# A change to a kernel

A Trainium2 kernel in Tile. Each change is traced through the code before it is run; then its result is given, and at the end why.

## The inputs

From the reference program:

~~~python
D_MODEL = 1024
BATCH = 1
SEQ = 256
DEPTH = 2
N_MIXERS = 2
EPS = 1e-6
LRU_WIDTH = 1280
LRU_BLOCKS = 10
LRU_BLOCK_W = LRU_WIDTH // LRU_BLOCKS
LRU_CONV = 4
LRU_C = 8.0
N_HEADS = 16
HEAD_DIM = 64
N_KV = 4
GROUP = N_HEADS // N_KV
N_BRANCH = 3
CMP_BLOCK = 32
CMP_STRIDE = 16
CMP_HIDDEN = 256
SEL_BLOCK = 64
N_SELECT = 8
WINDOW = 512
Q_BLOCK = 64
FORCED_BONUS = 1e4
NEG = -1e30
Q_COLS = N_HEADS * HEAD_DIM
KV_COLS = 2 * N_KV * HEAD_DIM
NSA_IN = Q_COLS + N_BRANCH * KV_COLS + N_BRANCH * N_HEADS
D_FF = 3072
FFN_CONV = 3
GRID_W = 64
CTX_LEN = 256
CONV_W = 512
CONV_K = 31
NA_HEADS = 8
NA_W = NA_HEADS * HEAD_DIM
NA_KH_MAX = 8
NA_KW = 16
NA_QCW = 16
NA_KCW = 32
NA_NCB = GRID_W // NA_QCW
GQA_Q_HEADS = 8
GQA_KV_HEADS = 2
GQA_Q_W = GQA_Q_HEADS * HEAD_DIM
GQA_KV_W = GQA_KV_HEADS * HEAD_DIM
Q_BLOCK_2 = 128
FFN_HIDDEN = ((8 * D_MODEL + 767) // 768) * 256
ROPE_THETA = 10000.0
NEG_2 = -1e30
IN_WIDTH = sum(IN_SPLITS)
_drawn_inputs = setup_inputs
def setup_inputs(seed=0):
    out = dict(first_inputs(seed))
    for name, value in second_inputs(seed + 1).items():
        if name != "x":
            out[name + "_2"] = value
    return out
def setup_inputs(seed=0):
    import zlib
    import numpy as np
    out = dict(_drawn_inputs(seed))
    spreads = {}
    factors = {'lru_gate_b': 3.116,
     'nsa_cmp_b1': 8.0,
     'ffn_conv_b': 3.666,
     'b_mod_2': 4.288,
     'norm1_g_2': 6.2,
     'norm2_g_2': 2.696,
     'conv_b_2': 8.0,
     'conv_ln_g_2': 6.082,
     'conv_ln_b_2': 8.0,
     'na_rpb_2': 8.0,
     'q_norm_g_2': 8.0,
     'k_norm_g_2': 8.0}
    for name, (base, spread) in spreads.items():
        noise = np.random.default_rng([zlib.crc32(name.encode()), seed]).standard_normal(out[name].shape)
        drawn = base * np.exp(spread * noise) if base else spread * noise
        out[name] = __import__('jax').numpy.asarray(drawn.astype(out[name].dtype))
    for name, factor in factors.items():
        out[name] = (out[name] * factor).astype(out[name].dtype)
    return out
~~~

## The kernel

This version passes the check below. Parts that the changes do not touch are left out, as marked.

~~~python
import numpy as np
import concourse.bass as bass
import concourse.tile as tile
from concourse import mybir
F32 = mybir.dt.float32
F32R = mybir.dt.float32r
AF = mybir.ActivationFunctionType
ALU = mybir.AluOpType
PSUM = bass.MemoryType.PSUM
EPS = 1e-6
NEG = -1e30
T = 256
NH = 16
SLOPES = [2.0 ** (-8.0 * (i + 1) / NH) for i in range(NH)]
# ... lines 15 to 32 left out
def head_order():
    return [((2 * p + hf) * 4 + r) for p in range(2) for r in range(4) for hf in range(2)]
def constants():
# ... lines 36 to 50 left out
    qs = np.zeros((128, 8), np.float32)
    ho = head_order()
    for i in range(8):
        for hf in range(2):
# ... lines 55 to 65 left out
    tt = np.arange(256)
# ... lines 67 to 69 left out
        hf, w = dd // 32, dd % 32
# ... lines 71 to 94 left out
def pack(inp):
# ... lines 96 to 168 left out
    for l in range(2):
        w = g["w_in_2"][l]
        a, nq_, nk_, nv, gq_, gk_, gv, gt = 0, 1024, 1536, 2048, 2560, 3072, 3200, 3328
        tiles = tcols(gk_, 1)
# ... lines 173 to 185 left out
        br = np.stack([g["w_conv_out_2"][l], g["w_na_out_2"][l], g["w_gqa_out_2"][l][gro]])
# ... lines 187 to 192 left out
def build(tc, A, out, stop=99):
# ... lines 194 to 196 left out
    copy = nc.scalar.copy
    mm = nc.tensor.matmul
    tt = nc.vector.tensor_tensor
    stt = nc.vector.scalar_tensor_tensor
    ts = nc.vector.tensor_scalar
    AX = mybir.AxisListType.X
    def pool(name, bufs=1, side="left", **kw):
        return tc.tile_pool(name=name, bufs=bufs, side=side, reuse_waits="tile", **kw)
    with ExitStack() as es:
        cp = es.enter_context(pool("cp"))
        wp = es.enter_context(pool("wp"))
        sp = es.enter_context(pool("sp"))
# ... lines 209 to 217 left out
        def V(name, i, n=1):
            o = VEC[name][0] + i
            return vec[:, o:o + n]
# ... lines 221 to 228 left out
        def wtile(ap, w=1024):
            raw = wp.tile([128, 1024], F32, name="raw", tag="raw", bufs=3)
            nc.sync.dma_start(raw[:, :w], ap)
            h = wp.tile([128, 1024], F32R, name="wh", tag="wh", bufs=4)
            l = wp.tile([128, 1024], F32R, name="wl", tag="wl", bufs=4)
            copy(h[:, :w], raw[:, :w])
            tt(l[:, :w], raw[:, :w], h[:, :w].bitcast(F32), op=ALU.subtract)
            return h[:, :w], l[:, :w]
        def mview(ch, k):
            return [c.rearrange("p (k c) -> p k c", k=k) for c in ch]
        def mtile(ap):
            return mview(wtile(ap), 8)
        def mm3(ps, w, xx, start, stop):
# ... lines 242 to 247 stand in the diff
        def bc(ap, n):
            return ap.unsqueeze(1).to_broadcast([ap.shape[0], n, ap.shape[1]])
        def v2(ps):
            return ps.rearrange("p (a t) -> p a t", a=2)
        def rsqrt_small(pl, src, n, scale, nm):
            r = pl.tile([128, n], F32, name=nm, bufs=2)
            v = pl.tile([128, n], F32, name=nm + "v", bufs=2)
            t = pl.tile([128, n], F32, name=nm + "t", bufs=2)
            act(r, src, AF.Sqrt, scale=scale, bias=epst)
            ts(v, src, scale, EPS, op0=ALU.mult, op1=ALU.add)
            nc.vector.reciprocal(r, r)
            tt(t, r, r, op=ALU.mult)
            tt(t, t, v, op=ALU.mult)
            ts(t, t, -0.5, 1.5, op0=ALU.mult, op1=ALU.add)
            tt(r, r, t, op=ALU.mult)
            return r
        def col_sums(ps, o, src, first, last, ncols=T):
            for t in range(ncols // 128):
                mm(ps[:, o + 2 * t:o + 2 * t + 2], src[:, 128 * t:128 * t + 128], one2, start=first and t == 0,
                   stop=last, skip_group_check=True)
        def spread(ps, r, c0, ntok, first=True):
            for t in range(ntok):
                mm(ps[:, 128 * t:128 * t + 128], r[:, c0 + 2 * t:c0 + 2 * t + 1].to_broadcast([128, 128]), ident,
                   start=first and t == 0, stop=True, skip_group_check=True)
# ... lines 272 to 274 left out
        def mm_ps(nm="mm"):
            return pmm.tile([128, 512], F32, name=nm, tag="mm", bufs=3)
        def ac_ps(nm="ac"):
            return pmm.tile([128, 512], F32, name=nm, tag="ac", bufs=4)
        xgh = p1.tile([128, 8, T], F32R, name="xgh")
        xgl = p1.tile([128, 8, T], F32R, name="xgl")
        xs = (xgh, xgl)
        class Norm:
            def __init__(self, gname, gi):
                self.g, self.gi = gname, gi
                self.ps = mm_ps("nps")
            def pair(self, i):
                for k in (2 * i, 2 * i + 1):
                    g = V(self.g, self.gi + k)
                    act(xgh[:, k], x[:, k], AF.Identity, scale=g)
                    stt(xgl[:, k], x[:, k], g, xgh[:, k].bitcast(F32), op0=ALU.mult, op1=ALU.subtract)
                sq = sp.tile([128, 2, T], F32, name="sq", bufs=2)
# ... lines 292 to 302 left out
        def out_proj(acc, ws, ys, first, last, on_pair=None):
# ... lines 304 to 324 left out
        def modulation():
# ... lines 326 to 333 left out
            def steps(l):
                for g in range(3):
# ... lines 336 to 345 left out
                    pt = pmm.tile([128, 512], F32, name="gm", tag="gm", bufs=1)
# ... lines 347 to 355 left out
        with pool("lru") as lp:
# ... lines 357 to 399 left out
            def gate_w(i):
                n = 1024 if i < 2 else 512
                raw = wp.tile([128, 1024], F32, name="raw", tag="raw", bufs=3)
# ... lines 403 to 459 left out
            for j in range(5):
# ... lines 461 to 463 left out
                ws = [wtile(A["lru_out"][2 * j + kk]) for kk in range(2)]
# ... lines 465 to 474 left out
        def conv_ffn(l, nm, next_norm):
            with pool(f"ffn{l}") as fp:
# ... lines 477 to 483 left out
                for j in range(13):
                    cur = None
                    if j < 12:
                        pab = []
                        for h in range(2):
                            ps = mm_ps("pab")
                            for i in range(2):
                                proj(ps[:, i * T:i * T + T], mtile(A[f"ffn_in{l}"][4 * j + 2 * h + i]), xs, first=i == 0)
                            pab.append(ps)
                        ap = apads[j % 2]
                        tt(ap[:, :, 2:258], v2(pab[0]), bc(nm.rstd, 2), op=ALU.mult)
                        cv = fp.tile([128, 2, T], F32, name="cv", bufs=2)
                        for i in range(2):
                            f = 2 * j + i
                            act(cv[:, i], ap[:, i, 2:258], AF.Identity, scale=V("ffn_cw", 72 * l + 48 + f),
                                bias=V("ffn_cb", 24 * l + f))
                            for k in range(2):
                                stt(cv[:, i], ap[:, i, k:k + T], V("ffn_cw", 72 * l + 24 * k + f), cv[:, i],
                                    op0=ALU.mult, op1=ALU.add)
                        act(cv, cv, AF.Gelu_apprx_tanh)
                        tt(cv, cv, bc(nm.rstd, 2), op=ALU.mult)
                        tt(cv, v2(pab[1]), cv, op=ALU.mult)
                        fh = fp.tile([128, 2, T], F32R, name="fh", bufs=2)
                        fl = fp.tile([128, 2, T], F32R, name="fl", bufs=2)
                        copy(fh, cv)
                        tt(fl, cv, fh.bitcast(F32), op=ALU.subtract)
                        cur = (fh, fl)
                    if prev is not None:
                        ws = [wtile(A[f"ffn_out{l}"][2 * (j - 1) + kk]) for kk in range(2)]
                        if j == 12:
                            nxt = next_norm()
                        out_proj(acc, ws, [[a[:, kk] for a in prev] for kk in range(2)], j == 1, j == 12,
                                 nxt and nxt.pair)
                    prev = cur
                nxt.finish()
            return nxt
        nm = conv_ffn(0, nm, lambda: Norm("nsa_g", 0))
        if stop == 2:
            return finish()
        with pool("nsa") as np_, ExitStack() as ph:
            px = ph.enter_context(pool("nsx"))
            rtok = nm.tok
            hrtok = np_.tile([128, 4], F32, name="hrtok")
            ts(hrtok, rtok, 0.5, None, op0=ALU.mult)
            w2 = np_.tile([128, 256], F32, name="w2")
            b1t = np_.tile([1, 512], F32, name="b1t")
            on64 = np_.tile([1, 64], F32, name="on64")
# ... lines 531 to 540 stand in the diff
            nc.gpsimd.memset(blk, 0.0)
            hz = px.tile([128, 2, 2, 4, 32], F32, name="hz")
            nc.gpsimd.memset(hz, 0.0)
            def in_pair(t0):
                ps = mm_ps()
                for i in range(2):
                    proj(ps[:, i * T:i * T + T], mtile(A["nsa_in"][t0 + i]), xs, first=i == 0)
                return ps
            for kv in range(2):
                ps = in_pair(2 * kv)
                st = px.tile([128, 2, T], F32, name="st", bufs=2)
                tt(st, v2(ps), bc(nm.rstd, 2), op=ALU.mult)
                bk = px.tile([128, 2, 2, T], F32, name=f"bk{kv}")
                for hf in range(2):
                    src = st[hf * 64:hf * 64 + 64]
# ... lines 556 to 558 left out
                pos = V("cmp_pos", 16 * kv, 16)
                dst = blk[:, kv].rearrange("p j (g c) -> p j g c", g=4)
                for hf in range(2):
                    pp = pos[:, 8 * hf:8 * hf + 8].unsqueeze(2).unsqueeze(3).to_broadcast([128, 8, 4, 15])
                    tt(dst[:, 8 * hf:8 * hf + 8, :, 0:15], v[:, :, :, hf:hf + 15, 0], pp, op=ALU.add)
            ph_ps = ac_ps("ph")
            def compress_part(q):
                w1 = []
                for kv in range(2):
                    raw = px.tile([128, 1024], F32, name="w1r", bufs=3)
                    nc.sync.dma_start(raw, A["cmp_w1"][kv, q])
                    w1.append(raw.rearrange("p (j c) -> p j c", j=4))
                for j in range(4):
                    for kv in range(2):
                        mm(ph_ps[kv * 64:kv * 64 + 64, 0:T], blk[:, kv, 4 * q + j], w1[kv][:, j],
                           start=q == 0 and j == 0, stop=False, skip_group_check=True)
            def keys(br):
# ... lines 576 to 585 stand in the diff
                pv = [mm_ps(f"pv{q}") for q in range(2)]
                for k0, nk in ((0, 3), (3, 3), (6, 2)):
                    ch = mview(wtile(A["nsa_v"][br, :, 280 * k0:280 * (k0 + nk)], 280 * nk), nk)
                    for q in range(2):
                        n = slice(q * 128, q * 128 + 128)
                        for k in range(nk):
                            kk = k0 + k
                            mm(pv[q][:, :280], xgh[:, kk, n], ch[0][:, k], start=kk == 0, stop=False)
                            mm(pv[q][:, :280], xgh[:, kk, n], ch[1][:, k], start=False, stop=False)
                            mm(pv[q][:, :280], xgl[:, kk, n], ch[0][:, k], start=False, stop=kk == 7)
                for q in range(2):
                    act(vs[:, q, br], pv[q][:, 0:T], AF.Identity, scale=rtok[:, 2 * q:2 * q + 1])
                    act(gts[:, q, 24 * br:24 * br + 24], pv[q][:, T:280], AF.Tanh, scale=hrtok[:, 2 * q:2 * q + 1])
            qf = np_.tile([128, 8, T], F32, name="qf")
            qh = np_.tile([128, 8, T], F32R, name="qh")
            ql = np_.tile([128, 8, T], F32R, name="ql")
            def queries(j):
                ps = in_pair(8 + 2 * j)
                for i in range(2):
                    m = 2 * j + i
                    stt(qf[:, m], ps[:, i * T:i * T + T], C("qsc", m, m + 1), nm.rstd, op0=ALU.mult, op1=ALU.mult)
                s = slice(2 * j, 2 * j + 2)
                copy(qh[:, s], qf[:, s])
                tt(ql[:, s], qf[:, s], qh[:, s].bitcast(F32), op=ALU.subtract)
# ... lines 610 to 621 left out
            ts(gts, gts, 1.0, 0.5, op0=ALU.add, op1=ALU.mult)
            for kv in range(2):
                mm(ph_ps[kv * 64:kv * 64 + 64, 0:T], on64, b1t[:, kv * T:kv * T + T],
                   start=False, stop=True, skip_group_check=True)
            hid = px.tile([128, T], F32, name="hid")
            act(hid, ph_ps[:, 0:T], AF.Gelu_apprx_tanh)
            pt = ac_ps("pt")
# ... lines 629 to 642 left out
            for hf in range(2):
                r = slice(hf * 64, hf * 64 + 64)
                nc.vector.tensor_copy(kcz[r, :, hf * 16:hf * 16 + 16], pkv[r, :, hf])
            vc = np_.tile([128, 2, 64], F32, name="vc")
            pvc = ac_ps("pvc")
            for p in range(2):
                for i in range(2):
                    mm(pvc[:, p * 64:p * 64 + 64], hz[:, i, p].rearrange("p a b -> p (a b)"),
                       w2[:, 128 + i * 64:192 + i * 64], start=i == 0, stop=i == 1)
            copy(vc, pvc[:, 0:128].rearrange("p (a b) -> p a b", a=2))
# ... lines 653 to 657 left out
            def cmp_attention(p):
                hs = slice(8 * p, 8 * p + 8)
                for q in range(2):
                    psc = ac_ps("psc")
                    for i in range(4):
                        mm(psc[:, 32 * i:32 * i + 32], qf[:, 4 * p + i, q * 128:q * 128 + 128], kcz[:, p],
                           start=True, stop=True)
                    sc = pa_.tile([128, 8, 16], F32, name="sc", bufs=2)
                    tt(sc, psc[:, 0:128].rearrange("p (h c) -> p h c", h=8),
                       bc(C("cmpd", 16 * q, 16 * q + 16), 8), op=ALU.add)
                    tt(sc, sc, C("slp", 8 * p, 8 * p + 8).unsqueeze(2).to_broadcast([128, 8, 16]), op=ALU.mult)
                    mx = pa_.tile([128, 8], F32, name="cmx", bufs=2)
                    nc.vector.tensor_reduce(mx, sc, axis=AX, op=ALU.max)
                    tt(sc, sc, mx.unsqueeze(2).to_broadcast([128, 8, 16]), op=ALU.subtract)
                    act(sc, sc, AF.Exp)
                    nc.vector.tensor_reduce(mx, sc, axis=AX, op=ALU.add)
                    nc.vector.reciprocal(mx, mx)
                    tt(mx, mx, gts[:, q, hs], op=ALU.mult)
                    tt(sc, sc, bc(C("cmpm", 16 * q, 16 * q + 16), 8), op=ALU.mult)
                    tt(pcz[:, q, p, :, 0:16], sc, mx.unsqueeze(2).to_broadcast([128, 8, 16]), op=ALU.mult)
                    ptc = ac_ps("ptc")
                    for i in range(2):
                        nc.tensor.transpose(ptc[:, 128 * i:128 * i + 128],
                                            pcz[:, q, p, 4 * i:4 * i + 4].rearrange("p a b -> p (a b)"), ident)
                    copy(pct[:, 2 * p:2 * p + 2, q * 128:q * 128 + 128], ptc[:, 0:256].rearrange("p (a b) -> p a b", a=2))
            dist = C("dist")
            qs = (qh, ql)
# ... lines 685 to 698 stand in the diff
                ls = pa_.tile([128, 2, 2, 2], F32, name="ls", bufs=3)
                for hf in range(2):
                    sl = SLOPES[head_order()[2 * i + hf]]
                    for br in range(2):
                        nc.vector.tensor_tensor_reduce(
                            p0[:, hf, br], s0[:, hf * 256 + br * 128:hf * 256 + br * 128 + 128], dist[:, 128:256],
                            sl, -3e38, op0=ALU.add, op1=ALU.max, accum_out=mx[:, hf, 0, br:br + 1])
                        nc.vector.tensor_tensor_reduce(
                            p1_[:, hf, br], s1[hf][:, br * T:br * T + T], dist,
                            sl, -3e38, op0=ALU.add, op1=ALU.max, accum_out=mx[:, hf, 1, br:br + 1])
                ts(mx, mx, -1.0, None, op0=ALU.mult)
                for hf in range(2):
                    for br in range(2):
                        act(p0[:, hf, br], p0[:, hf, br], AF.Exp, bias=mx[:, hf, 0, br:br + 1],
                            accum_out=ls[:, hf, 0, br:br + 1])
                        act(p1_[:, hf, br], p1_[:, hf, br], AF.Exp, bias=mx[:, hf, 1, br:br + 1],
                            accum_out=ls[:, hf, 1, br:br + 1])
                nc.vector.reciprocal(ls, ls)
                gv = gts.rearrange("p q (b h) -> p q b h", b=3)[:, :, 1:3, 2 * i:2 * i + 2]
                tt(ls, ls, gv.rearrange("p q b h -> p h q b"), op=ALU.mult)
                tt(p0, p0, ls[:, :, 0].unsqueeze(3).to_broadcast([128, 2, 2, 128]), op=ALU.mult)
                for hf in range(2):
                    tt(p1_[:, hf], p1_[:, hf], ls[:, hf, 1].unsqueeze(2).to_broadcast([128, 2, T]), op=ALU.mult)
                pta = pa_.tile([128, 2, 2, T], F32, name="pta", bufs=2)
                ptb = pa_.tile([128, 2, 2, 128], F32, name="ptb", bufs=2)
                tb = ac_ps("tb")
                for hf in range(2):
                    ta = ac_ps("ta")
                    for br in range(2):
                        nc.tensor.transpose(ta[:, br * T:br * T + 128], p0[:, hf, br], ident)
                        nc.tensor.transpose(ta[:, br * T + 128:br * T + T], p1_[:, hf, br, 0:128], ident)
                        nc.tensor.transpose(tb[:, hf * 256 + br * 128:hf * 256 + br * 128 + 128],
                                            p1_[:, hf, br, 128:256], ident)
                    copy(pta[:, hf], v2(ta))
                copy(ptb, tb.rearrange("p (a b t) -> p a b t", a=2, b=2))
                po = ac_ps("po")
                for kt in range(2):
                    for br in range(2):
                        for hf in range(2):
                            c = slice((2 * p + hf) * 64, (2 * p + hf) * 64 + 64)
                            n = slice(128 * kt, T)
                            mm(po[hf * 64:hf * 64 + 64, n], vs[:, kt, br, c], (ptb if kt else pta)[:, hf, br],
                               start=kt == 0 and br == 0, stop=False, skip_group_check=True)
                for hf in range(2):
                    r0 = 32 * (2 * (i % 2) + hf)
                    mm(po[hf * 64:hf * 64 + 64, 0:T], vc[r0:r0 + 32, p], pct[r0:r0 + 32, i // 2],
                       start=False, stop=True, skip_group_check=True)
                copy(qh[:, i], po[:, 0:T])
                tt(ql[:, i], po[:, 0:T], qh[:, i].bitcast(F32), op=ALU.subtract)
# ... lines 748 to 752 left out
            for j in range(4):
                ws = [wtile(A["nsa_out"][2 * j + kk]) for kk in range(2)]
# ... lines 755 to 772 left out
                t = sp.tile([128, T], F32, name="nt", bufs=2)
# ... lines 774 to 776 left out
        class Stats:
# ... lines 778 to 780 left out
            def tile(self, k):
                sq = sp.tile([128, 2, T], F32, name="sq", bufs=2)[:, 0]
                act(sq, self.src[:, k], AF.Square)
                col_sums(self.ps, 0, sq, k == 0, k == 7)
# ... lines 785 to 788 left out
        class FinalNorm:
            def __init__(self):
                self.ps = mm_ps("fps")
            def pair(self, i):
                for k in (2 * i, 2 * i + 1):
                    g = V("fin_g", k)
                    sq = sp.tile([128, 2, T], F32, name="sq", bufs=2)
                    s1, s2 = sq[:, 0], sq[:, 1]
# ... lines 797 to 811 left out
        with pool("cx0", side="right") as c0:
            cx = c0.tile([128, 8, T], F32, name="cx0")
            nc.sync.dma_start(cx, A["ctxT"])
            st = Stats(cx, ac_ps)
            for k in range(8):
                st.tile(k)
# ... lines 818 to 821 left out
        def mm_ps(nm="mm"):
            turn[0] += 1
            if turn[0] % 4 == 0:
                return pmm.tile([128, 512], F32, name=nm, tag="gm", bufs=1)
            return pmm.tile([128, 512], F32, name=nm, tag="mm", bufs=3)
# ... lines 827 to 830 left out
        def out_group(aps, ys, l, gate, streams, N, last):
            stats = {}
            nk = len(ys)
# ... lines 834 to 846 left out
            ws = [mview(wtile(a), nk) for a in aps]
# ... lines 848 to 861 left out
        def modulation_rows(gd, l):
            sc = []
            for s in range(2):
                cb = gd.tile([128, 1024], F32, name=f"cb{s}")
# ... lines 866 to 882 left out
        def layer(l):
            nq = 2 if l == 0 else 1
            NQ = nq * T
# ... lines 886 to 889 left out
            v3 = lambda a: a.rearrange("p (s t) -> p s t", s=nq)
            e_tg, e_of, e_la, e_oh = ExitStack(), ExitStack(), ExitStack(), ExitStack()
            tgp = e_tg.enter_context(pool(f"tg{l}", side="right"))
            ofp = e_of.enter_context(pool(f"of{l}"))
            of = [ofp.tile([128, 4, NQ], F32, name=f"of{b}") for b in range(3)]
            la = e_la.enter_context(pool(f"la{l}"))
            y = of[0]
            cwh = la.tile([128, 124], F32, name="cwh")
            ts(cwh, V("cw", 124 * l, 124), 0.5, None, op0=ALU.mult)
            pk = ac_ps("gk")
# ... lines 900 to 902 left out
            pv = [mm_ps(f"pv{q}") for q in range(4)]
            def v_mm(pv, qs_, chs):
                for q in qs_:
                    n = slice(q * 128, q * 128 + 128)
                    for (k0, nk), c in zip(V_PIECES, chs):
                        for k in range(nk):
                            kk = k0 + k
                            mm(pv[q][:, :320], hh[:, kk, n], c[0][:, k], start=kk == 0, stop=False)
                            mm(pv[q][:, :320], hh[:, kk, n], c[1][:, k], start=False, stop=False)
                            mm(pv[q][:, :320], hl[:, kk, n], c[0][:, k], start=False, stop=kk == 7)
            proj(pk[:, T:512], ch, hs, n=slice(T, 512))
            v_mm(pv, (2, 3), vch)
            proj(pk[:, 0:T], ch, hs, n=slice(0, T), first=False)
            v_mm(pv, (0, 1), vch)
            for q in (2, 3, 0, 1):
                copy(vv[:, q, 0:320], pv[q][:, 0:320])
            with pool(f"gq{l}") as gp:
                raw = gp.tile([128, 5, 512], F32, name="raw5")
                pss = ac_ps("pss")
                first = [True]
                def head_sums(i, n, ps):
                    copy(raw[:, i, 0:n], ps[:, 0:n])
                    sq = gp.tile([128, 512], F32, name="hsq", bufs=1)
                    act(sq[:, 0:n], ps[:, 0:n], AF.Square)
                    for t in range(n // 128):
                        o = 8 * i + 2 * t
                        mm(pss[:, o:o + 2], sq[:, 128 * t:128 * t + 128], C("bones"), start=first[0], stop=True,
                           skip_group_check=True)
                        first[0] = False
                head_sums(0, 512, pk)
                for i in range(1, 5):
# ... lines 934 to 944 stand in the diff
                    rq = sp.tile([128, 40], F32, name="rq0")
                    r_ = rsqrt_small(sp, pss[:, 0:8], 8, 1.0 / 64, "rk")
                    nc.vector.tensor_copy(rq[:, 0:8], r_)
                    r_ = rsqrt_small(sp, pss[:, 8:40].rearrange("p (i t) -> p i t", i=4)[:, :, 0:4], 16, 1.0 / 64, "rq")
                    nc.vector.tensor_copy(rq[:, 8:40].rearrange("p (i t) -> p i t", i=4)[:, :, 0:4],
                                          r_.rearrange("p (i t) -> p i t", i=4))
                def head_norm(i):
                    n = 512 if i == 0 else NQ
                    rw = raw[:, i, 0:n]
                    pb = ac_ps("hn")
                    for t in range(n // 128):
                        o = 8 * i + 2 * t
                        for hf in range(2):
                            mm(pb[hf * 64:hf * 64 + 64, 128 * t:128 * t + 128],
                               rq[:, o + hf:o + hf + 1].to_broadcast([128, 64]), ident,
                               start=t == 0, stop=True, skip_group_check=True)
                    stt(rw, rw, V("kn", l) if i == 0 else qg8, pb[:, 0:n], op0=ALU.mult, op1=ALU.mult)
                    pr = ac_ps("pr")
                    mm(pr[:, 0:T], C("rotm"), raw[:, i, 0:T], start=True, stop=True)
                    t = gp.tile([128, 512], F32, name="hsq", bufs=1)
                    tt(t[:, 0:T], pr[:, 0:T], C("sin"), op=ALU.mult)
# ... lines 966 to 975 stand in the diff
                pv = [mm_ps(f"pv{q}") for q in range(4)]
                v_mm(pv, range(4), vch)
                for q in range(4):
                    copy(vv[:, q, 320:640], pv[q][:, 0:320])
                ups = []
                for c in range(4):
                    u = la.tile([128, nq, 286], F32, name=f"up{c}")
                    nc.gpsimd.memset(u, 0.0)
                    ups.append(u)
                    pa = tile_proj(5 + 2 * c, NQ, mm_ps("ca"))
                    pb = tile_proj(6 + 2 * c, NQ, mm_ps("cb"))
                    th = la.tile([128, 512], F32, name="pp", bufs=3)
                    act(th[:, 0:NQ], pb[:, 0:NQ], AF.Tanh, scale=0.5)
                    stt(u[:, :, 15:15 + T], v3(th[:, 0:NQ]), 1.0, v3(pa[:, 0:NQ]), op0=ALU.add, op1=ALU.mult)
                tgs = {}
                def gate(m, b):
                    if (m, b) in tgs:
                        return
                    ps = tile_proj(21 + 3 * m + b, NQ, mm_ps("pg"))
                    t = tgp.tile([128, NQ], F32, name="tg", bufs=6 if nq == 2 else 12)
                    act(t, ps[:, 0:NQ], AF.Tanh, scale=0.5)
                    tgs[m, b] = t
                fill = [(m, b) for m in range(4) for b in range(3)][:6 if nq == 2 else 12]
                def filler(n):
# ... lines 1000 to 1016 stand in the diff
                                    nc.vector.tensor_tensor_reduce(
                                        p[:, 0:T], s[:, 0:T], bias[:, q, hf], 1.0, -3e38,
                                        op0=ALU.add, op1=ALU.max, accum_out=sm[:, 0:1])
                                    nc.vector.tensor_reduce(sm[:, 1:2], s[:, T:512], axis=AX, op=ALU.max)
                                    ts(sm[:, 2:3], sm[:, 0:1], sm[:, 1:2], -1.0, op0=ALU.max, op1=ALU.mult)
                                    act(p[:, 0:T], p[:, 0:T], AF.Exp, bias=sm[:, 2:3], accum_out=sm[:, 3:4])
                                    act(p[:, T:512], s[:, T:512], AF.Exp, bias=sm[:, 2:3], accum_out=sm[:, 4:5])
                                    tt(sm[:, 5:6], sm[:, 3:4], sm[:, 4:5], op=ALU.add)
                                else:
                                    nc.vector.tensor_reduce(sm[:, 1:2], s[:, 0:nk], axis=AX, op=ALU.max)
# ... lines 1027 to 1039 stand in the diff
                            for hf in range(2):
                                c = vcols[hf]
                                mm(po[hf * 64:hf * 64 + 64, 0:T], vv[:, k, c:c + 64], pts[hf][:, k - k0],
                                   start=k == k0, stop=k == 3, skip_group_check=True)
                        copy(o[:, st * T:st * T + T], po[:, 0:T])
                for i in range(4):
                    qh = gp.tile([128, NQ], F32R, name="gqh", bufs=1)
# ... lines 1047 to 1070 stand in the diff
                    act(qh, ps[:, 0:NQ], AF.Copy, scale=0.125)
                    stt(ql, ps[:, 0:NQ], 0.125, qh.bitcast(F32), op0=ALU.mult, op1=ALU.subtract)
                    return qh, ql
                nxt = na_proj(0)
                for i in range(4):
                    bias = gp.tile([128, 2, 2, T], F32, name="rpb", bufs=1)
                    nc.sync.dma_start(bias, A["rpb"][l, i])
                    cur = nxt
# ... lines 1079 to 1120 stand in the diff
            ol = [ohp.tile([128, 4, NQ], F32R, name=f"ol{b}") for b in range(3)]
            for b in (2, 1, 0):
                for c in range(4):
                    copy(oh[b][:, c], of[b][:, c])
                    tt(ol[b][:, c], of[b][:, c], oh[b][:, c].bitcast(F32), op=ALU.subtract)
            e_of.close()
            nonlocal cxp
            if l == 0:
                cxp = es.enter_context(pool("cx"))
                cxt = cxp.tile([128, 8, T], F32, name="cx")
                nc.sync.dma_start(cxt, A["ctxT"])
                streams[1:] = [cxt]
            sts = streams[:nq]
            with pool(f"mg{l}") as mp:
                for grp in range(2):
                    ys = []
                    for pr in (2 * grp, 2 * grp + 1):
                        ym = mp.tile([128, 2, NQ], F32, name="ym", bufs=1)
                        for b in (2, 1, 0):
                            w = mview(wtile(A[f"w_br{l}"][pr, b]), 4)
                            for mi in range(2):
                                gate(2 * pr + mi, b)
                                tg = tgs[2 * pr + mi, b]
                                pb = ac_ps("pb")
                                for k in range(4):
                                    mm3(pb[:, 0:NQ], [c[:, k, mi * 128:mi * 128 + 128] for c in w],
                                        (oh[b][:, k], ol[b][:, k]), k == 0, k == 3)
                                if b == 2:
                                    stt(ym[:, mi], tg, 1.0, pb[:, 0:NQ], op0=ALU.add, op1=ALU.mult)
                                else:
                                    stt(tg, tg, 1.0, pb[:, 0:NQ], op0=ALU.add, op1=ALU.mult)
                                    tt(ym[:, mi], ym[:, mi], tg, op=ALU.add)
                        yh = mp.tile([128, 2, NQ], F32R, name="yh", bufs=2)
                        yl = mp.tile([128, 2, NQ], F32R, name="yl", bufs=2)
                        act(yh, ym, AF.Copy, scale=0.5)
                        stt(yl, ym, 0.5, yh.bitcast(F32), op0=ALU.mult, op1=ALU.subtract)
                        ys += [(yh[:, i], yl[:, i]) for i in range(2)]
                    st = out_group([A[f"w_out{l}"][4 * grp + k] for k in range(4)], ys, l, 16, sts, NQ, grp == 1)
            e_oh.close()
            e_tg.close()
            with pool(f"gd{l}") as gd, pool(f"ff{l}") as fp:
# ... lines 1162 to 1165 left out
                for nf in (4, 4, 4, 4, 2, 4):
# ... lines 1167 to 1189 left out
                    st = out_group(aps, [(gh[:, k], gl[:, k]) for k in range(nf)], l, 40, sts, NQ, f0 == 22)
            return st
        streams = [x]
        st = layer(0)
# ... lines 1194 to 1199 left out
        st = layer(1)
# ... lines 1201 to 1205 left out
def kernel(**inputs):
# ... lines 1207 to 1211 left out
    for name, a in d.items():
        a = np.ascontiguousarray(a)
        arrays[f"in_{name}"] = a
        A[name] = nc.dram_tensor(f"in_{name}", a.shape, mybir.dt.from_np(a.dtype), kind="ExternalInput").ap()
# ... lines 1216 to 1221 left out
~~~

## The check

Each version is built for the chip and then run in the instruction-level simulator with its race detector on. The run must end, and the outputs must be finite and agree with the reference within bounds. A version can fail by a data race, a semaphore race, a deadlock, NaN or inf, wrong values, a read of memory that it has not written, or a refusal by the build. The simulator fills memory that was never written with NaN and refuses most reads of bytes that still belong to an earlier tile. Tile gives a tile its slot at its first write; tiles of one tag take their slots in the order in which the code first writes them, while other ready work may be reordered; a deadlock over slots is found when the kernel is built. The race detector takes semaphore waits and drains, with what follows from them, as order. Queue order serves between TensorE's matmuls and transposes, except in the row-tile case below; on another engine it does not order a compute instruction's write after an earlier compute instruction's read, whatever the distance. It also counts as data races, when nothing orders them, two engines on one PSUM bank and 32-partition quadrant, reads included; two matmuls from different row tiles of one tiling mode into one bank and quadrant; and two Pool instructions in which different Q7 cores both read or both write the same 16 partitions, the cores being counted from each operand's start partition. A wait on an engine's compute instruction covers its earlier compute instructions. Most reads of SBUF or PSUM bytes last written under another tensor's name are refused, padding included.

## Change 1, to the kernel above

~~~diff
--- before.py
+++ after.py
@@ -242,6 +242,11 @@
             mm(ps, w[0], xx[0], start=start, stop=False, skip_group_check=True)
             mm(ps, w[0], xx[1], start=False, stop=False, skip_group_check=True)
             mm(ps, w[1], xx[0], start=False, stop=stop, skip_group_check=True)
+        def mm3_halves(pss, ws, xs):
+            for j, (a, b) in enumerate(((0, 0), (0, 1), (1, 0))):
+                for hf in range(2):
+                    r = slice(hf * 64, hf * 64 + 64)
+                    mm(pss[hf], ws[a][r], xs[b][r], start=j == 0, stop=j == 2, skip_group_check=True)
         def proj(ps, ch, xs, n=slice(0, T), first=True):
             for k in range(8):
                 mm3(ps, [c[:, k] for c in ch], [a[:, k, n] for a in xs], first and k == 0, k == 7)
@@ -531,10 +536,8 @@
             nc.sync.dma_start(w2, A["cmp_w2"])
             nc.sync.dma_start(b1t, A["cmp_b1"])
             nc.gpsimd.memset(on64, 1.0)
-            kzh = np_.tile([128, 4, 2, T], F32R, name="kzh")
-            kzl = np_.tile([128, 4, 2, T], F32R, name="kzl")
-            nc.gpsimd.memset(kzh.bitcast(F32), 0.0)
-            nc.gpsimd.memset(kzl.bitcast(F32), 0.0)
+            kzh = np_.tile([128, 2, 2, T], F32R, name="kzh")
+            kzl = np_.tile([128, 2, 2, T], F32R, name="kzl")
             kcz = np_.tile([128, 2, 32], F32, name="kcz")
             nc.gpsimd.memset(kcz, 0.0)
             blk = px.tile([128, 2, 16, 64], F32, name="blk")
@@ -576,10 +579,8 @@
                 ps = in_pair(4 + 2 * br)
                 kf = px.tile([128, 2, T], F32, name="kf")
                 tt(kf, v2(ps), bc(nm.rstd, 2), op=ALU.mult)
-                for hf in range(2):
-                    r = slice(hf * 64, hf * 64 + 64)
-                    copy(kzh[r, hf::2, br], kf[r])
-                    tt(kzl[r, hf::2, br], kf[r], kzh[r, hf::2, br].bitcast(F32), op=ALU.subtract)
+                copy(kzh[:, :, br], kf)
+                tt(kzl[:, :, br], kf, kzh[:, :, br].bitcast(F32), op=ALU.subtract)
             vs = np_.tile([128, 2, 2, T], F32, name="vs")
             gts = np_.tile([128, 2, 48], F32, name="gts")
             def values(br):
@@ -685,14 +686,13 @@
             def attention(i):
                 p = i // 4
                 s0 = mm_ps("s0")
-                s1 = []
+                s1 = [mm_ps("s1") for _ in range(2)]
+                mm3_halves(s1, [a[:, i, 128:256] for a in qs],
+                           [a[:, p].rearrange("p a t -> p (a t)") for a in (kzh, kzl)])
                 for hf in range(2):
-                    g = 2 * p + hf
-                    mm3(s0[:, hf * 256:hf * 256 + 256], [a[:, i, 0:128] for a in qs],
-                        [a[:, g, :, 0:128] for a in (kzh, kzl)], hf == 0, True)
-                    s1.append(mm_ps("s1"))
-                    mm3(s1[hf], [a[:, i, 128:256] for a in qs],
-                        [a[:, g].rearrange("p a t -> p (a t)") for a in (kzh, kzl)], True, True)
+                    r = slice(hf * 64, hf * 64 + 64)
+                    mm3(s0[:, hf * 256:hf * 256 + 256], [a[r, i, 0:128] for a in qs],
+                        [a[r, p, :, 0:128] for a in (kzh, kzl)], hf == 0, True)
                 p0 = pa_.tile([128, 2, 2, 128], F32, name="p0", bufs=3)
                 p1_ = pa_.tile([128, 2, 2, T], F32, name="p1", bufs=3)
                 mx = pa_.tile([128, 2, 2, 2], F32, name="mx", bufs=3)
@@ -934,11 +934,7 @@
                     head_sums(i, NQ, tile_proj(i, NQ, mm_ps("gq")))
                 qg8 = gp.tile([128, 1], F32, name="qg8")
                 ts(qg8, V("qn", l), 0.125, None, op0=ALU.mult)
-                gkz = []
-                for hf in range(2):
-                    gkz.append((gp.tile([128, 512], F32R, name=f"gkh{hf}"), gp.tile([128, 512], F32R, name=f"gkl{hf}")))
-                    for a in gkz[hf]:
-                        nc.gpsimd.memset(a.bitcast(F32), 0.0)
+                gkz = [gp.tile([128, 512], F32R, name=f"gk{i}") for i in range(2)]
                 if nq == 2:
                     rq = rsqrt_small(sp, pss[:, 0:40], 40, 1.0 / 64, "rq")
                 else:
@@ -966,10 +962,8 @@
                     tt(raw[:, i, 0:T], raw[:, i, 0:T], C("cos"), op=ALU.mult)
                     tt(raw[:, i, 0:T], raw[:, i, 0:T], t[:, 0:T], op=ALU.add)
                 head_norm(0)
-                for hf in range(2):
-                    r = slice(hf * 64, hf * 64 + 64)
-                    copy(gkz[hf][0][r], raw[r, 0])
-                    tt(gkz[hf][1][r], raw[r, 0], gkz[hf][0][r].bitcast(F32), op=ALU.subtract)
+                copy(gkz[0], raw[:, 0])
+                tt(gkz[1], raw[:, 0], gkz[0].bitcast(F32), op=ALU.subtract)
                 for i in range(1, 5):
                     head_norm(i)
                 vch = [mview(wtile(A[f"w_v{l}"][1, :, 320 * k0:320 * (k0 + n)], 320 * n), n) for k0, n in V_PIECES]
@@ -1000,17 +994,55 @@
                     for _ in range(n):
                         if fill:
                             gate(*fill.pop(0))
-                def attend(qs, kz, vcols, o, bias):
+                def conv_branch():
+                    for c in range(4):
+                        yc = v3(y[:, c])
+                        act(yc, ups[c][:, :, 0:T], AF.Identity, scale=cwh[:, c:c + 1], bias=V("cb", 4 * l + c))
+                        for k in range(1, 31):
+                            stt(yc, ups[c][:, :, k:k + T], cwh[:, 4 * k + c:4 * k + c + 1], yc,
+                                op0=ALU.mult, op1=ALU.add)
+                            yield
+                    nt = NQ // 128
+                    pm = ac_ps("pm")
+                    for c in range(4):
+                        col_sums(pm, 0, y[:, c], c == 0, c == 3, NQ)
+                    mt = la.tile([128, 8], F32, name="mt")
+                    ts(mt[:, 0:2 * nt], pm[:, 0:2 * nt], -1.0 / 512, None, op0=ALU.mult)
+                    pn = ac_ps("pn")
+                    spread(pn, mt, 0, nt)
+                    pq = ac_ps("pq")
+                    for c in range(4):
+                        tt(y[:, c], pn[:, 0:NQ], y[:, c], op=ALU.add)
+                        sq = la.tile([128, 512], F32, name="pp", bufs=3)
+                        act(sq[:, 0:NQ], y[:, c], AF.Square)
+                        col_sums(pq, 0, sq, c == 0, c == 3, NQ)
+                        yield
+                    r = rsqrt_small(sp, pq[:, 0:2 * nt], 2 * nt, 1.0 / 512, "rl")
+                    pr = ac_ps("prl")
+                    spread(pr, r, 0, nt)
+                    hg = la.tile([128, 8], F32, name="hg")
+                    ts(hg[:, 0:4], V("ln_g", 4 * l, 4), 0.5, None, op0=ALU.mult)
+                    ts(hg[:, 4:8], V("ln_b", 4 * l, 4), 0.5, None, op0=ALU.mult)
+                    for c in range(4):
+                        tt(y[:, c], pr[:, 0:NQ], y[:, c], op=ALU.mult)
+                        sq = la.tile([128, 512], F32, name="pp", bufs=3)
+                        act(sq[:, 0:NQ], y[:, c], AF.Tanh, scale=hg[:, c:c + 1], bias=hg[:, 4 + c:5 + c])
+                        ts(y[:, c], y[:, c], hg[:, c:c + 1], hg[:, 4 + c:5 + c], op0=ALU.mult, op1=ALU.add)
+                        stt(y[:, c], sq[:, 0:NQ], 1.0, y[:, c], op0=ALU.add, op1=ALU.mult)
+                        yield
+                conv = conv_branch()
+                def attend(qs, ks_, vcols, o, bias, pace):
                     for st in range(nq):
                         ks = slice(0, 512) if st == 0 else slice(T, 512)
                         nk = 512 if st == 0 else T
-                        pts = []
-                        for hf in range(2):
-                            pt = la.tile([128, 4, T], F32, name="pt", bufs=3)
-                            for q in range(2):
-                                n0 = st * T + q * 128
-                                s = mm_ps("s")
-                                mm3(s[:, 0:nk], [a[:, n0:n0 + 128] for a in qs], [a[:, ks] for a in kz[hf]], True, True)
+                        nkt = nk // 128
+                        pts = [la.tile([128, 4, T], F32, name="pt", bufs=3) for _ in range(2)]
+                        for q in range(2):
+                            n0 = st * T + q * 128
+                            ss = [mm_ps("s") for _ in range(2)]
+                            mm3_halves([s[:, 0:nk] for s in ss], [a[:, n0:n0 + 128] for a in qs], [a[:, ks] for a in ks_])
+                            for hf in range(2):
+                                s = ss[hf]
                                 p = la.tile([128, 512], F32, name="pp", bufs=3)
                                 sm = la.tile([128, 8], F32, name="sm", bufs=6)
                                 if bias is not None and st == 0:
@@ -1027,13 +1059,15 @@
                                     ts(sm[:, 2:3], sm[:, 1:2], -1.0, None, op0=ALU.mult)
                                     act(p[:, 0:nk], s[:, 0:nk], AF.Exp, bias=sm[:, 2:3], accum_out=sm[:, 5:6])
                                 nc.vector.reciprocal(sm[:, 6:7], sm[:, 5:6])
-                                ts(p[:, 0:nk], p[:, 0:nk], sm[:, 6:7], None, op0=ALU.mult)
+                                done = ts(p[:, 0:nk], p[:, 0:nk], sm[:, 6:7], None, op0=ALU.mult)
+                                with tc.issue_after(done.ins):
+                                    for _ in range(pace):
+                                        next(conv, None)
                                 tp = ac_ps("tp")
-                                nkt = nk // 128
                                 for k in range(nkt):
                                     nc.tensor.transpose(tp[:, k * 128:k * 128 + 128], p[:, k * 128:k * 128 + 128], ident)
-                                copy(pt[:, 0:nkt, q * 128:q * 128 + 128], tp[:, 0:nk].rearrange("p (k t) -> p k t", k=nkt))
-                            pts.append(pt)
+                                copy(pts[hf][:, 0:nkt, q * 128:q * 128 + 128],
+                                     tp[:, 0:nk].rearrange("p (k t) -> p k t", k=nkt))
                         po = ac_ps("po")
                         k0 = 0 if st == 0 else 2
                         for k in range(k0, 4):
@@ -1047,24 +1081,15 @@
                     ql = gp.tile([128, NQ], F32R, name="gql", bufs=1)
                     copy(qh, raw[:, 1 + i, 0:NQ])
                     tt(ql, raw[:, 1 + i, 0:NQ], qh.bitcast(F32), op=ALU.subtract)
-                    attend((qh, ql), gkz, [256, 576], of[2][:, i], None)
+                    attend((qh, ql), gkz, [256, 576], of[2][:, i], None, 3 if nq == 2 else 5)
                     filler(1)
             with pool(f"na{l}") as gp:
-                kzs = []
-                for b in range(2):
-                    kk = [(gp.tile([128, 512], F32R, name=f"nkh{b}{hf}"), gp.tile([128, 512], F32R, name=f"nkl{b}{hf}"))
-                          for hf in range(2)]
-                    for pr_ in kk:
-                        for a in pr_:
-                            nc.gpsimd.memset(a.bitcast(F32), 0.0)
-                    kzs.append(kk)
+                kzs = [[gp.tile([128, 512], F32R, name=f"nk{b}{i}") for i in range(2)] for b in range(2)]
                 def na_proj(i):
                     ps = tile_proj(13 + 2 * i, 512, mm_ps("nk"))
                     kz = kzs[i % 2]
-                    for hf in range(2):
-                        r = slice(hf * 64, hf * 64 + 64)
-                        copy(kz[hf][0][r], ps[r, 0:512])
-                        tt(kz[hf][1][r], ps[r, 0:512], kz[hf][0][r].bitcast(F32), op=ALU.subtract)
+                    copy(kz[0], ps)
+                    tt(kz[1], ps, kz[0].bitcast(F32), op=ALU.subtract)
                     ps = tile_proj(14 + 2 * i, NQ, mm_ps("nq"))
                     qh = gp.tile([128, NQ], F32R, name="nqh", bufs=2)
                     ql = gp.tile([128, NQ], F32R, name="nql", bufs=2)
@@ -1079,42 +1104,11 @@
                     if i < 3:
                         nxt = na_proj(i + 1)
                     c0 = (i // 2) * 320 + (i % 2) * 128
-                    attend(cur, kzs[i % 2], [c0, c0 + 64], of[1][:, i], bias)
+                    attend(cur, kzs[i % 2], [c0, c0 + 64], of[1][:, i], bias, 2 if nq == 2 else 4)
                     filler(1)
+            for _ in conv:
+                pass
             filler(12)
-            with pool(f"cv{l}") as cv:
-                for c in range(4):
-                    yc = v3(y[:, c])
-                    act(yc, ups[c][:, :, 0:T], AF.Identity, scale=cwh[:, c:c + 1], bias=V("cb", 4 * l + c))
-                    for k in range(1, 31):
-                        stt(yc, ups[c][:, :, k:k + T], cwh[:, 4 * k + c:4 * k + c + 1], yc, op0=ALU.mult, op1=ALU.add)
-                nt = NQ // 128
-                pm = ac_ps("pm")
-                for c in range(4):
-                    col_sums(pm, 0, y[:, c], c == 0, c == 3, NQ)
-                mt = cv.tile([128, 8], F32, name="mt")
-                ts(mt[:, 0:2 * nt], pm[:, 0:2 * nt], -1.0 / 512, None, op0=ALU.mult)
-                pn = ac_ps("pn")
-                spread(pn, mt, 0, nt)
-                sq = cv.tile([128, NQ], F32, name="lsq", bufs=2)
-                pq = ac_ps("pq")
-                for c in range(4):
-                    tt(y[:, c], pn[:, 0:NQ], y[:, c], op=ALU.add)
-                    sq = cv.tile([128, NQ], F32, name="lsq", bufs=2)
-                    act(sq, y[:, c], AF.Square)
-                    col_sums(pq, 0, sq, c == 0, c == 3, NQ)
-                r = rsqrt_small(sp, pq[:, 0:2 * nt], 2 * nt, 1.0 / 512, f"rl")
-                pr = ac_ps("prl")
-                spread(pr, r, 0, nt)
-                hg = cv.tile([128, 8], F32, name="hg")
-                ts(hg[:, 0:4], V("ln_g", 4 * l, 4), 0.5, None, op0=ALU.mult)
-                ts(hg[:, 4:8], V("ln_b", 4 * l, 4), 0.5, None, op0=ALU.mult)
-                for c in range(4):
-                    tt(y[:, c], pr[:, 0:NQ], y[:, c], op=ALU.mult)
-                    sq = cv.tile([128, NQ], F32, name="lsq", bufs=2)
-                    act(sq, y[:, c], AF.Tanh, scale=hg[:, c:c + 1], bias=hg[:, 4 + c:5 + c])
-                    ts(y[:, c], y[:, c], hg[:, c:c + 1], hg[:, 4 + c:5 + c], op0=ALU.mult, op1=ALU.add)
-                    stt(y[:, c], sq, 1.0, y[:, c], op0=ALU.add, op1=ALU.mult)
             e_la.close()
             ohp = e_oh.enter_context(pool(f"oh{l}", side="right"))
             oh = [ohp.tile([128, 4, NQ], F32R, name=f"oh{b}") for b in range(3)]
~~~

### Trace

1. Hunks, in order.
- H1: new `mm3_halves`: three K=64 matmuls per half, alternating partitions 0:64 and 64:128, into `pss[0]` and `pss[1]`.
- H2: `kzh`, `kzl` shrink from [128,4,2,T] to [128,2,2,T]; two GpSimd memsets go.
- H3: `keys(br)` writes `kzh[:, :, br]`, `kzl[:, :, br]` on all 128 partitions.
- H4: `attention(i)`: `s1` through `mm3_halves`; `s0` through `mm3` on operands sliced by `r`; tag "mm", bufs=3.
- H5, H6: `gkz` becomes two full tiles `gk0`, `gk1`, with no memset.
- H7: the conv branch becomes the generator `conv_branch`, its tiles in pool `la` (tags "pp", "mt", "hg") and tag "ac"; `attend` takes two `pts` and two `ss` at once.
- H8: `next(conv, None)` runs `pace` times under `tc.issue_after(done.ins)`; the copy goes to `pts[hf]`.
- H9: pace 3 or 5 for GQA; `kzs` become full tiles without memsets.
- H10: pace 2 or 4 for NA; the generator is drained before `filler(12)`; pool `cv` goes.

2. H1, flags and banks. Each `pss[hf]` gets `start=True` at j=0 and accumulates at j=1, 2. The pairs (0,0), (0,1), (1,0) are those of `mm3`. Are two row tiles writing one bank? The callers pass `s1 = [mm_ps("s1") for _ in range(2)]` and `ss = [mm_ps("s") for _ in range(2)]`. These are two live [128,512] fp32 tiles of 2 KiB per partition, one bank each. Half 0 and half 1 therefore land in different banks. Stationary and moving operands share the slice `r`, so both start at partition 0 or both at 64.

3. H2, H3, written bytes. `copy(kzh[:, :, br], kf)` has shape [128,2,T] on both sides. With br = 0 and 1 every byte of both tiles is written, given that the calls to `keys` (left out) cover both branches. The memsets covered only the zero halves, which no longer exist, and no wait was carried by them except toward those tiles.

4. H4, values. Before, group g = 2p+hf sat in slot `hf::2` index p, holding `kf[r, p]` on partitions `r` and zero elsewhere, so a K=128 product equalled a K=64 product over `r`. Now `a[r, p]` is the same `kf[r, p]`. For i=0, p=0; for i=5 and i=7, p=1. The rearranged moving operand is [64, 512], one bank of output. For `s0`, hf=0 has `start=True` on columns 0:256, clearing the bits of the bank on all four quadrants; hf=1 with `start=False` finds columns 256:512 clear and overwrites. The arithmetic is unchanged.

5. H4, slots. The first writes come in the order `s1[0]`, `s1[1]`, `s0`: three tiles of tag "mm" with bufs=3, the same three live tiles as before. All are released by the `tensor_tensor_reduce` calls, which need no "mm" tile. No cycle forms.

6. H4, the `s0` matmuls. The line is `mm3(s0[:, hf * 256:hf * 256 + 256], [a[r, i, 0:128] for a in qs], [a[r, p, :, 0:128] for a in (kzh, kzl)], hf == 0, True)`. For i=0 the TensorE stream is:
- hf=0: three matmuls, operands on partitions 0:64, output `s0[:, 0:256]`, partitions 0:128.
- hf=1: three matmuls, operands on partitions 64:128, output `s0[:, 256:512]`, partitions 0:128.

The Trainium skill, "TensorE: Matmul & The Clock Gate", states that the row of the tile position follows the operands' start partition. So hf=0 is the row tile at 0 and hf=1 the row tile at 64, both K=64 and M=128, one tiling mode. `s0` is one tile, one bank, and both halves write all four quadrants of it. Disjoint columns do not separate them: the Trainium skill, "PSUM — Partial Sum Buffer", states that different row tiles may not access one bank together, that software must synchronise them, and that such writes raise the collision error.

7. What orders hf=0's third matmul before hf=1's first? They are neighbours in the queue, and the check accepts queue order on TensorE except across row tiles of one tiling mode on one bank and quadrant. Tile gives two TensorE instructions queue order only. Could a semaphore wait chain them? hf=1's first matmul reads `qh[64:128, i, 0:128]` and `kzh[64:128, p]`, written by ScalarE in `queries` and `keys`, long before and independent of hf=0's matmuls. No engine reads `s0` between the halves; the first reader, `tensor_tensor_reduce`, is traced after both. Nothing orders the pair. The old code used K=128 operands, a single full tile, so the hazard is new. The passing `mm(po[hf * 64:hf * 64 + 64, 0:T], vc[r0:r0 + 32, p], ...)` also changes row tile, but its outputs lie on partitions 0:64 and 64:128, different quadrants, so it gives no cover. This is a race on the first call of `attention`.

8. H5, H6, H9. `copy(gkz[0], raw[:, 0])` writes [128,512], filled by `head_sums(0, 512, pk)`. `copy(kz[0], ps)` reads a full 512-column projection; the old code read `ps[r, 0:512]`, which is the same region if `tile_proj` (left out) returns the whole tile. `na_proj(i + 1)` writes `kzs[(i+1) % 2]` while `attend` reads `kzs[i % 2]`.

9. H7, H8, generator count. Yields: 4×30 + 4 + 4 = 128. Layer 0 (nq=2): 8 sites per `attend`, GQA 4×8×3 = 96, NA 4×8×2 = 64. NA thus has 16 `next` calls per i: 97–112 and 113–128 fall in i=0 and 1. Call 120 ends the taps, 121 creates `pm`, `pn`, `pq`, and 125 creates `prl`. Layer 1 (nq=1): 4 sites, GQA 80, NA 16 per i, with calls 113–128 in i=2. The drain loop finishes whatever remains.

10. Slots around calls 121–128. Tag "ac" has bufs=4. In layer 0 the sites pull 121–122, 123–124, 125–126, 127–128, all in st=1 of i=1. `pm` is released after `mt`; `pn` and `pq` live to calls 124 and 125; `tp` makes three. At 125 `prl` arrives with `pn` done, and `po` follows call 128. At most three or four are live. For "pp" (bufs=3), the current `p` waits for its transposes, traced after the conv steps, while each `sq` is freed by `col_sums` or the closing `stt`, neither needing those transposes to finish. In layer 1 four `sq` rotate through the two other slots. Two `pts` fit in bufs=3. `col_sums(pq, 0, sq, ..., NQ)` reads only columns 0:NQ, which `act(sq[:, 0:NQ], ...)` wrote. No cycle is found.

11. Space. The key tiles shrink by half, `lsq` goes, and `mt`, `hg` add 64 bytes per partition.

12. Weighing. Values, written bytes and slots close in steps 2–5 and 8–11. The one fault is in steps 6–7: two row tiles write the bank of `s0` on the same quadrants with only queue order between them. It does not depend on the schedule and is met in the first `attention` call, ahead of all conv-branch code. A build-time slot deadlock would come earlier, but step 10 finds none. The forecast is a data race on `s0`.

Verdict before the run: it fails with a data race (chance of passing: 8 in 100).

### Result

The version failed with a data race.

~~~text
PsumBankConflict: PSUM bank conflict (core 0): PE WRITE(s0_4850) and the earlier PE WRITE(s0_4850) both use PSUM bank 0, partitions 0-31, and nothing orders them: the earlier instruction is PE instruction #3111 and engine PE is only synchronized with PE instructions through #3100. PSUM collision: two Tensor Engine matmuls from different row tiles (stationary operands at SBUF partitions 0 and 64, tiling mode 64x128) write the same PSUM bank quadrant (partitions 0-127 and 0-127) without ordering. The PE array runs different row tiles of one tiling mode concurrently; on trn2 this is NRT error 1004 (PSUM_COLLISION) at 4 or more fp32 columns per matmul and silently wrong sums at 1-2 columns.
Prior Instruction I-4861 :  PE Matmult out=[dt.float32@s0_4850_set:[[512, 128], [1, 256]]] in=[dt.float32r@kzh_4037_set:[[1024, 64], [256, 2], [1, 128]], dt.float32r@ql_4190_set:[[2048, 64], [1, 128]]] start_tensor_calc=False stop_tensor_calc=True tile_size=(64, 128) tile_position=(0, 0) 
Current Instruction I-4862 :  PE Matmult out=[dt.float32@s0_4850_set+256:[[512, 128], [1, 256]]] in=[dt.float32r@kzh_4037_set+65536:[[1024, 64], [256, 2], [1, 128]], dt.float32r@qh_4189_set+131072:[[2048, 64], [1, 128]]] start_tensor_calc=False stop_tensor_calc=False tile_size=(64, 128) tile_position=(64, 0) 
~~~

## Trying a fix

Steps 6 and 7 found this fault. I-4861 is hf=0's third `s0` matmul (`ql`, tile position (0, 0)). I-4862 is hf=1's first (`qh`, tile position (64, 0)), writing from column 256. Both use bank 0 in mode 64x128; PE is synchronized only through #3100, short of #3111. Each half needs its own bank.

~~~diff
--- before.py
+++ after.py
@@ -686,12 +686,10 @@
             def attention(i):
                 p = i // 4
-                s0 = mm_ps("s0")
+                s0 = [mm_ps("s0"), ac_ps("s0b")]
                 s1 = [mm_ps("s1") for _ in range(2)]
                 mm3_halves(s1, [a[:, i, 128:256] for a in qs],
                            [a[:, p].rearrange("p a t -> p (a t)") for a in (kzh, kzl)])
-                for hf in range(2):
-                    r = slice(hf * 64, hf * 64 + 64)
-                    mm3(s0[:, hf * 256:hf * 256 + 256], [a[r, i, 0:128] for a in qs],
-                        [a[r, p, :, 0:128] for a in (kzh, kzl)], hf == 0, True)
+                mm3_halves([s[:, 0:256] for s in s0], [a[:, i, 0:128] for a in qs],
+                           [a[:, p, :, 0:128] for a in (kzh, kzl)])
                 p0 = pa_.tile([128, 2, 2, 128], F32, name="p0", bufs=3)
                 p1_ = pa_.tile([128, 2, 2, T], F32, name="p1", bufs=3)
@@ -702,5 +700,5 @@
                     for br in range(2):
                         nc.vector.tensor_tensor_reduce(
-                            p0[:, hf, br], s0[:, hf * 256 + br * 128:hf * 256 + br * 128 + 128], dist[:, 128:256],
+                            p0[:, hf, br], s0[hf][:, br * 128:br * 128 + 128], dist[:, 128:256],
                             sl, -3e38, op0=ALU.add, op1=ALU.max, accum_out=mx[:, hf, 0, br:br + 1])
                         nc.vector.tensor_tensor_reduce(
~~~

Each `s0` half gets a live tile and bank of its own, with its own `start=True`, so no bank sees two row tiles without a reader between. Tag "mm" still holds three tiles per call. Tag "ac" gains one, freed by the reduces before `tb`, `ta` and `po` need its slot, and no bank is added. The first build ended, so the conv slots close. What remains is an "ac" tile held across left-out lines, or a later fault hidden so far. Chance of passing: 86 in 100.

The patched version passed the check.

The run confirms that a PSUM tile per half removes the race, in the simulator and not on a chip. The patch cures the fault and keeps the halved key tiles and K=64 products; the cost is one more "ac" tile per call. The forecast's "no bank sees two row tiles without a reader between" is false: the closing `vc` matmuls into `po` use several row tiles, on different quadrants. No other printed place needs mending.

## Why change 1 failed

Queue order between TensorE instructions does not serve across row tiles of one tiling mode on one bank and quadrant: the Trainium skill, "PSUM — Partial Sum Buffer", makes the software synchronise them. The kernel before the change was protected by its zero-padded keys: K=128 operands form one full tile, where queue order serves. A chip would be harmed: the same page reports error 1004 for such writes at 4 or more columns, and these have 256.

The trace in hindsight. Steps 6 and 7 decided it. One sentence of step 3 is false as worded: `nc.gpsimd.memset(kzh.bitcast(F32), 0.0)` and its twin for `kzl` wrote the whole tiles, not only the zero halves. Only those halves needed the zeros, so the step's conclusion stands. The counts of step 9 hold: 128 yields, 96 and 64 calls in layer 0, 80 for GQA in layer 1. Steps 3 and 8 rested on left-out lines: the calls to `keys` and the body of `tile_proj`. The first run got past the build, which settles the slot doubt of steps 5 and 10 for the change. The patched version alters only `attention`, so its pass bears out the conclusions of steps 3, 8 and 10 in the simulator. No second fault showed.

To carry over. When zero-padded K=128 operands are replaced by partition slices such as 0:64 and 64:128, check each PSUM tile for matmuls from both slices on the same quadrants with nothing but queue order between them: disjoint columns of one bank do not separate row tiles, while a tile per half does.
